# A change to a kernel

A Trainium2 kernel in Tile for eight cores. Each change is traced through the code before it is run; then its result is given, and at the end why.

## The inputs

From the reference program:

~~~python
D_MODEL = 1024
BATCH = 1
SEQ = 1024
DEPTH = 1
CHUNK = 64
D_MIX = D_MODEL
D_CONV = D_MIX // 2
CONV_GROUPS = 8
CONV_WIDTH = 31
HEAD_DIM = 64
N_HEADS = (D_MIX - D_CONV) // HEAD_DIM
N_KV = 2
GROUP = N_HEADS // N_KV
WINDOW = 128
WINDOW_CHUNKS = WINDOW // CHUNK
IN_COLS = 2 * D_CONV + N_HEADS * HEAD_DIM + 2 * N_KV * HEAD_DIM
N_EXPERTS = 32
TOP_K = 4
D_FF = D_MODEL
SWIGLU_LIMIT = 7.0
SWIGLU_ALPHA = 1.702
EXPERT_BLOCK = 128
EPS = 1e-5
kernel_name = "hybrid_conformer_swa_sink_moe_block"
_drawn_inputs = setup_float32
def setup_float32(seed: int = 0) -> dict:
    key = jax.random.key(0)
    ks = jax.random.split(key, 20)
    f32 = jnp.float32
    nrm = lambda k, shape, s: jax.random.normal(k, shape, f32) * s
    return {
        "x": nrm(ks[0], (BATCH, SEQ, D_MODEL), 1.0),
        "norm1_g": 1.0 + nrm(ks[1], (D_MODEL,), 0.02),
        "w_in": nrm(ks[2], (D_MODEL, IN_COLS), D_MODEL ** -0.5),
        "conv_w": nrm(ks[3], (CONV_WIDTH, D_CONV), CONV_WIDTH ** -0.5),
        "conv_b": nrm(ks[4], (D_CONV,), 0.02),
        "conv_ln_g": 1.0 + nrm(ks[5], (D_CONV,), 0.02),
        "conv_ln_b": nrm(ks[6], (D_CONV,), 0.02),
        "q_norm_g": 1.0 + nrm(ks[7], (HEAD_DIM,), 0.02),
        "k_norm_g": 1.0 + nrm(ks[8], (HEAD_DIM,), 0.02),
        "sinks": nrm(ks[9], (N_HEADS,), 1.0),
        "w_out": nrm(ks[10], (D_MIX, D_MODEL), D_MIX ** -0.5),
        "norm2_g": 1.0 + nrm(ks[11], (D_MODEL,), 0.02),
        "router_w": nrm(ks[12], (D_MODEL, N_EXPERTS), D_MODEL ** -0.5),
        "router_b": nrm(ks[13], (N_EXPERTS,), 0.01),
        "w1": nrm(ks[14], (N_EXPERTS, D_MODEL, 2 * D_FF), D_MODEL ** -0.5),
        "b1": nrm(ks[15], (N_EXPERTS, 2 * D_FF), 0.02),
        "w2": nrm(ks[16], (N_EXPERTS, D_FF, D_MODEL), D_FF ** -0.5),
        "b2": nrm(ks[17], (N_EXPERTS, D_MODEL), 0.02),
    }
def setup_float32(seed=0):
    import zlib
    import numpy as np
    out = dict(_drawn_inputs(seed))
    spreads = {}
    factors = {'q_norm_g': 6.055, 'k_norm_g': 3.577, 'sinks': 4.121, 'b1': 5.498, 'b2': 6.289}
    for name, (base, spread) in spreads.items():
        noise = np.random.default_rng([zlib.crc32(name.encode()), seed]).standard_normal(out[name].shape)
        drawn = base * np.exp(spread * noise) if base else spread * noise
        out[name] = __import__('jax').numpy.asarray(drawn.astype(out[name].dtype))
    for name, factor in factors.items():
        out[name] = (out[name] * factor).astype(out[name].dtype)
    return out
def setup_inputs():
    return {k: jnp.asarray(v).astype(jnp.bfloat16) for k, v in setup_float32(0).items()}
~~~

## The kernel

This version passes the check below. Parts that the changes do not touch are left out, as marked.

~~~python
import numpy as np
import ml_dtypes
import concourse.bass as bass
from concourse import mybir
from concourse.libnrt import PhysicalAddress, get_dma_mask_from_physical
from concourse.replica_groups import logical_to_physical_core_id
BF = mybir.dt.bfloat16
F32 = mybir.dt.float32
U32 = mybir.dt.uint32
I32 = mybir.dt.int32
ET = mybir.EngineType
AF = mybir.ActivationFunctionType
OP = mybir.AluOpType
AX = mybir.AxisListType
GROUPS = [list(range(8))]
EPS = 1e-5
W = 32
NE = 4
def input_shard_spec():
    return {}
def kernel(tc, ins, outs):
    nc = tc.nc
    out = outs[0]
    PS = bass.MemoryType.PSUM
    V, S, P, T, G = nc.vector, nc.scalar, nc.sync, nc.tensor, nc.gpsimd
# ... lines 26 to 41 left out
    with ExitStack() as es:
        big = es.enter_context(tc.tile_pool(name="big", bufs=1))
        wk = es.enter_context(tc.tile_pool(name="wk", bufs=1))
        pa = es.enter_context(tc.tile_pool(name="pa", bufs=5, space=PS))
        pcp = es.enter_context(tc.tile_pool(name="pcp", bufs=1, space=PS))
        pt = es.enter_context(tc.tile_pool(name="pt", bufs=2, space=PS))
        def bank():
            return pa.tile([128, 512], F32, name="bank")
        def tbank():
            return pt.tile([128, 1024], BF, name="tbank")
        es.enter_context(tc.manual_schedule(engines={ET.PE, ET.Activation, ET.DVE, ET.SP}))
        front = es.enter_context(ExitStack())
        front.enter_context(tc.manual_schedule(engines={ET.Pool}))
# ... lines 55 to 57 left out
        F = 2 * K48
        D = 3 * K48
        M = 3 * K48 + 32768
        r0 = [R0]
        def early(shape, dtype, name):
            n = int(np.prod(shape[1:])) * (4 if dtype in (F32, U32, I32) else 2)
            t = big.tile(shape, dtype, name=name, offset=r0[0])
            r0[0] += (n + 31) // 32 * 32
            assert r0[0] <= R0 + 8192
            return t
        xb = big.tile([128, 1024], BF, name="xb", offset=M)
        xa = big.tile([128, 1024], BF, name="xa", offset=F + 30720)
        w_qkv = [big.tile([128, 2, 768], BF, name=f"w_qkv{i}", offset=F + 3072 * i) for i in range(4)]
        w_cv = [big.tile([128, 4, 1024], BF, name=f"w_cv{i}", offset=F + 12288 + 8192 * i) for i in range(2)]
        w_o = [big.tile([128, 4, 1024], BF, name=f"w_o{i}", offset=F + 32768 + 8192 * i) for i in range(2)]
        win = ins["w_in"].rearrange("(k p) f -> p k f", p=128)
        wout = ins["w_out"].rearrange("(k p) f -> p k f", p=128)
        cb = wk.tile([128, 512], BF, name="cb")
        ident, tri, iota, ones = cb[:, 0:128], cb[:, 128:256], cb[:, 256:288], cb[:, 384:512]
# ... lines 77 to 79 left out
        S.dma_start(out=cb[:], in_=c_bf[:])
        S.dma_start(out=w_qkv[0][:], in_=win[:, 0:2, 1024:1792])
        S.dma_start(out=rowsA[0:8, :], in_=ins["norm1_g"][:].rearrange("(r c) -> r c", c=128))
        S.dma_start(out=rowsB[:], in_=ins["conv_w"][:, :].flatten().rearrange("(r c) -> r c", c=128))
        P.dma_start(out=xb[:], in_=ins["x"][0, bass.ds(pid * 128, 128), :])
        hoff = (pid * 128 + 960) % 1024
        P.dma_start(out=xa[0:64, :], in_=ins["x"][0, bass.ds(hoff, 64), :])
        P.dma_start(out=xa[64:128, :], in_=ins["x"][0, bass.ds(pid * 128, 64), :])
        flag = wk.tile([64, 1], F32, name="flag")
# ... lines 89 to 91 left out
        P.dma_start(out=flag[:], in_=c_fl[bass.ds(pid, 1), :, :].rearrange("o p f -> (o p) f"))
        P.dma_start(out=mrow[:], in_=c_mk[bass.ds(pid, 1), :])
        for i in range(2):
            P.dma_start(out=w_cv[i][:], in_=win[:, 4 * i:4 * i + 4, 0:1024])
        G.dma_start(out=rowsA[8:16, :], in_=ins["norm2_g"][:].rearrange("(r c) -> r c", c=128))
        G.dma_start(out=rowsA[16:80, :], in_=ins["b1"][bass.ds(pidg * 4, 4), :].rearrange("e (r c) -> (e r) c", c=128))
        G.dma_start(out=rowsA[80:81, 0:64], in_=ins["q_norm_g"][:].rearrange("(r c) -> r c", r=1))
        G.dma_start(out=rowsA[81:82, 0:64], in_=ins["k_norm_g"][:].rearrange("(r c) -> r c", r=1))
# ... lines 100 to 105 left out
        G.dma_start(out=cvb[:], in_=ins["conv_b"][:].rearrange("(r c) -> r c", r=1))
        lngb = big.tile([128, 2, 512], BF, name="lngb", offset=M + 14336)
        G.dma_start(out=lngb[:, 0, :], in_=ins["conv_ln_g"][:].rearrange("(r c) -> r c", r=1).partition_broadcast(128))
        G.dma_start(out=lngb[:, 1, :], in_=ins["conv_ln_b"][:].rearrange("(r c) -> r c", r=1).partition_broadcast(128))
        rwt = early([128, 8, 32], BF, "rwt")
        G.dma_start(out=rwt[:], in_=ins["router_w"].rearrange("(k p) f -> p k f", p=128))
        rbt = early([128, 32], BF, "rbt")
        G.dma_start(out=rbt[:], in_=ins["router_b"][:].rearrange("(r c) -> r c", r=1).partition_broadcast(128))
        b2t = big.tile([32, 1024], BF, name="b2t", offset=M + 16384)
        G.dma_start(out=b2t[:], in_=ins["b2"][:, :])
# ... lines 116 to 118 left out
        for e in range(NE):
            base = (e % 3) * K48
            w1t.append([big.tile([128, 2048], BF, name=f"w1_{e}_{k}", offset=base + 4096 * k) for k in range(8)])
            w2t.append([big.tile([128, 2, 1024], BF, name=f"w2_{e}_{k}", offset=base + 32768 + 4096 * k) for k in range(4)])
        gate = [None]
        def gated(load):
            if gate[0] is not None:
                tc.add_manual_dep(load.ins, gate[0].ins.name,
                                  mybir.DependencyInfo(mybir.DependencyClass.Sync, mybir.DependencyReason.DATA),
                                  reason="the exchange goes before the later experts' weights")
        def load_w1(e, ks=range(8)):
            src1 = ins["w1"][bass.ds(pid * 4 + e, 1)].rearrange("o (k p) f -> p (o k) f", p=128)
            for k in ks:
                gated(P.dma_start(out=w1t[e][k][:], in_=src1[:, k, :]))
        def load_w2(e):
            src2 = ins["w2"][bass.ds(pid * 4 + e, 1)].rearrange("o (k p) f -> p (o k) f", p=128)
            for k in range(4):
                gated(P.dma_start(out=w2t[e][k][:], in_=src2[:, 2 * k:2 * k + 2, :]))
        load_w1(0)
        load_w2(0)
        load_w1(1, range(4))
        nhalf = wk.tile([128, 16], F32, name="nhalf")
        V.memset(nhalf[:], -0.5)
        onesf = big.tile([128, 128], F32, name="onesf", offset=D + 32256)
        V.memset(onesf[:], 1.0)
        identf = early([128, 128], F32, "identf")
        V.tensor_copy(identf[:], ident)
        oi = wk.tile([1, 9, 4], I32, name="oi")
        V.memset(oi[:], 0)
        xls, xgs, sgs = [], [], []
        for lst, nme in ((xls, "xl"), (xgs, "xg"), (sgs, "sg")):
            for i in range(3 if nme == "xl" else 2):
                t = wk.tile([128, 256], BF, name=f"{nme}{i}")
                V.memset(t[:], 0.0)
                lst.append(t)
        yc = wk.tile([128, 2, 4, 256], BF, name="yc")
        V.memset(yc[:], 0.0)
        vA = wk.tile([128, 82], F32, name="vA")
        vB = early([128, 124], BF, "vB")
        g1m = wk.tile([128, 8], F32, name="g1m")
        uh = big.tile([128, 8, 192], BF, name="uh", offset=R1)
        ul = big.tile([128, 8, 192], BF, name="ul", offset=R1 + 3072)
        uc = big.tile([128, 8, 160], BF, name="uc", offset=R1 + 6144)
        junk = big.tile([128, 1024], BF, name="junk", offset=F + 28672)
# ... lines 163 to 173 left out
        tg = pcp.tile([128, 512], F32, name="pc")
        T.matmul(tg[:, 0:8], lhsT=rowsA[0:8, :], rhs=ident[0:8, 0:8], start=True, stop=True)
        V.tensor_scalar(out=g1m[:], in0=tg[:, 0:8], scalar1=-1.0, scalar2=None, op0=OP.add)
# ... lines 177 to 181 left out
        S.activation(out=uh[:, :, 0:64], in_=t3, func=AF.Copy)
        g1b = g1m[:].unsqueeze(2)
        V.tensor_tensor(out=ul[:, 0:4, 64:192], in0=uh[:, 0:4, 64:192], in1=g1b[:, 0:4].to_broadcast([128, 4, 128]), op=OP.mult)
        V.tensor_tensor(out=ul[:, 4:8, 64:192], in0=uh[:, 4:8, 64:192], in1=g1b[:, 4:8].to_broadcast([128, 4, 128]), op=OP.mult)
        V.tensor_tensor(out=ul[:, :, 0:64], in0=uh[:, :, 0:64], in1=g1b.to_broadcast([128, 8, 64]), op=OP.mult)
        V.tensor_copy(vB[:], tb1[:, 512:636])
        V.tensor_tensor(out=uc[:], in0=uh[:, :, 32:192], in1=ul[:, :, 32:192], op=OP.add)
        e2 = wk.tile([128, 2], F32, name="e2")
        ms = wk.tile([128, 2], F32, name="ms")
        rab = wk.tile([128, 2], F32, name="rab")
        for i, src in ((1, xb), (0, xa)):
            S.activation(out=junk[:], in_=src[:], func=AF.Square, accum_out=ms[:, i:i + 1])
        V.tensor_scalar(out=ms[:], in0=ms[:], scalar1=1.0 / 1024, scalar2=EPS, op0=OP.mult, op1=OP.add)
        V.tensor_scalar(out=e2[:], in0=ms[:], scalar1=64 * EPS, scalar2=None, op0=OP.mult)
        G.tensor_tensor(out=rab[:], in0=ms[:], in1=nhalf[:, 0:2], op=OP.pow)
        ra, rb = rab[:, 0:1], rab[:, 1:2]
        diag = big.tile([128, 4, 31, 128], BF, name="diag", offset=D)
# ... lines 199 to 202 left out
        def taps(eng, ct, t0):
            tn = min(4, 31 - t0)
            if eng is S:
                for t in range(t0, t0 + tn):
                    S.activation(out=diag[:, ct, t, :], in_=ident, func=AF.Copy, scale=vBf[:, t * 4 + ct:t * 4 + ct + 1])
                return
            eng.tensor_tensor(out=diag[:, ct, t0:t0 + tn, :], in0=ident.unsqueeze(1).to_broadcast([128, tn, 128]),
                              in1=vB3[:, ct, t0:t0 + tn].unsqueeze(2).to_broadcast([128, tn, 128]), op=OP.mult)
        dgb = big.tile([128, 128], F32, name="dgb", offset=D + 31744)
# ... lines 212 to 218 left out
        V.tensor_scalar(out=dgb[:], in0=identf[:], scalar1=rb, scalar2=0.5, op0=OP.mult, op1=OP.mult)
        V.tensor_scalar(out=dga[:], in0=identf[0:64, 0:64], scalar1=ra[0:64, :], scalar2=0.5, op0=OP.mult, op1=OP.mult)
        V.tensor_scalar(out=dga[:], in0=dga[:], scalar1=flag[:], scalar2=None, op0=OP.mult)
# ... lines 222 to 227 left out
        for c in range(4):
            for grp in range(2):
                for i, u in enumerate((uh, ul)):
                    for kk in range(2):
                        k = 2 * c + kk
                        f = dict(start=(i == 0 and k == 0), stop=(i == 1 and k == 7))
                        if grp == 0:
                            T.matmul(pskB[:, 0:256], lhsT=u[:, k, 64:192], rhs=w_qkv[c][:, kk, 512:768], **f)
                            T.matmul(pskA[:, 0:256], lhsT=u[:, k, 0:128], rhs=w_qkv[c][:, kk, 512:768], **f)
                        else:
                            T.matmul(psq[:, 0:512], lhsT=u[:, k, 64:192], rhs=w_qkv[c][:, kk, 0:512], **f)
        tbv = tbank()
        T.transpose(tbv[:, 0:82], rowsA[:], ident[0:82, 0:82])
        V.tensor_copy(vA[:], tbv[:, 0:82])
        g2T = vA[:, 8:16]
        gqk = wk.tile([64, 1], F32, name="gqk")
        V.tensor_scalar(out=gqk[:], in0=vA[0:64, 80:81], scalar1=vA[0:64, 81:82], scalar2=8.0, op0=OP.mult, op1=OP.mult)
        sinkf = early([128, 4], F32, "sinkf")
        V.tensor_copy(sinkf[:], sinkr[:])
        b1l = wk.tile([128, 64], F32, name="b1l")
        V.tensor_scalar(out=b1l[:], in0=vA[:, 16:80], scalar1=1.0, scalar2=None, op0=OP.add)
        pb = pcp.tile([128, 512], F32, name="pc")
        T.matmul(pb[:, 32:160], lhsT=onesf[:], rhs=dgb[:], start=True, stop=True)
        T.matmul(pb[:, 0:32], lhsT=onesf[0:64, :], rhs=dga[:, 32:64], start=True, stop=True)
        rbh = early([128, 160], F32, "rbh")
        S.activation(out=rbh[:], in_=pb[:, 0:160], func=AF.Copy)
        ssq = wk.tile([128, 12], F32, name="ssq")
        sq = big.tile([128, 512], F32, name="sq", offset=M + 12288)
        sq2 = big.tile([128, 256], F32, name="sq2", offset=R1 + 15104)
        rq = wk.tile([128, 12], F32, name="rq")
        qn = big.tile([128, 8, 64], F32, name="qn", offset=R1 + 9984)
        kn = big.tile([128, 2, 2, 64], F32, name="kn", offset=R1 + 12032)
        S.activation(out=sq2[:, 0:128], in_=pskA[:, 0:128], func=AF.Square)
        S.activation(out=sq2[:, 128:256], in_=pskB[:, 0:128], func=AF.Square)
        V.tensor_reduce(out=ssq[:, 8:12], in_=sq2[:].rearrange("p (h d) -> p h d", d=64), axis=AX.X, op=OP.add)
        k3 = ssq[:, 8:12].rearrange("p (i g) -> p i g", i=2)
        V.tensor_tensor(out=k3, in0=k3, in1=e2[:].unsqueeze(2).to_broadcast([128, 2, 2]), op=OP.add)
        G.tensor_tensor(out=rq[:, 8:12], in0=ssq[:, 8:12], in1=nhalf[:, 0:4], op=OP.pow)
        S.activation(out=sq[:], in_=psq[:, 0:512], func=AF.Square)
        V.tensor_reduce(out=ssq[:, 0:8], in_=sq[:].rearrange("p (h d) -> p h d", d=64), axis=AX.X, op=OP.add)
        V.tensor_scalar(out=ssq[:, 0:8], in0=ssq[:, 0:8], scalar1=e2[:, 1:2], scalar2=None, op0=OP.add)
        G.tensor_tensor(out=rq[:, 0:8], in0=ssq[:, 0:8], in1=nhalf[:, 0:8], op=OP.pow)
        for p in onG[9:]:
            taps(G, *p)
        vv = []
        for i, (ps, r) in enumerate(((pskA, ra), (pskB, rb))):
            t = early([128, 2, 2, 64], BF, f"v{i}")
            S.activation(out=t[:], in_=ps[:, 128:256].rearrange("p (g d) -> p g d", g=2).unsqueeze(2).to_broadcast([128, 2, 2, 64]),
                         func=AF.Copy, scale=r)
            vv.append(t)
        for i, ps in enumerate((pskA, pskB)):
            V.tensor_tensor(out=kn[:, i], in0=ps[:, 0:128].rearrange("p (h d) -> p h d", d=64),
                            in1=rq[:, 8 + 2 * i:10 + 2 * i].unsqueeze(2).to_broadcast([128, 2, 64]), op=OP.mult)
        z = big.tile([128, 4, 160], BF, name="z", offset=R1 + 8704)
        kT = big.tile([64, 2, 2, 128], F32, name="kT", offset=R1 + 4096)
        qT = big.tile([64, 2, 8, 64], F32, name="qT", offset=R1)
        rb2 = rbh[:].unsqueeze(1).to_broadcast([128, 2, 160])
        gss = [big.tile([128, 2, 160], F32, name=f"gs{cp}", offset=F + 9216 + 1280 * cp) for cp in range(2)]
        def conv_in(cp):
            pv, pg = bank(), bank()
            for part, ps in ((1, pg), (0, pv)):
                for c2 in range(2):
                    col = part * 512 + (cp * 2 + c2) * 128
                    for k in range(8):
                        T.matmul(ps[:, c2 * 160:(c2 + 1) * 160], lhsT=w_cv[k // 4][:, k % 4, col:col + 128], rhs=uc[:, k, :],
                                 start=(k == 0), stop=(k == 7))
            return pv, pg
        def gate_a(cp, pg):
            V.tensor_tensor(out=gss[cp][:], in0=pg[:, 0:320].rearrange("p (c t) -> p c t", c=2), in1=rb2, op=OP.mult)
            S.activation(out=gss[cp][:], in_=gss[cp][:], func=AF.Tanh)
        def gate_b(cp, pv):
            V.scalar_tensor_tensor(out=gss[cp][:], in0=gss[cp][:], scalar=1.0, in1=rb2, op0=OP.add, op1=OP.mult)
            V.tensor_tensor(out=z[:, cp * 2:cp * 2 + 2, :], in0=gss[cp][:], in1=pv[:, 0:320].rearrange("p (c t) -> p c t", c=2), op=OP.mult)
        pv0, pg0 = conv_in(0)
        gate_a(0, pg0)
        V.tensor_tensor(out=qn[:], in0=psq[:, 0:512].rearrange("p (h d) -> p h d", d=64),
                        in1=rq[:, 0:8].unsqueeze(2).to_broadcast([128, 8, 64]), op=OP.mult)
# ... lines 305 to 309 left out
        S.activation(out=kT[:].rearrange("p a g c -> p (a g c)"), in_=tk[0:64, 0:512], func=AF.Copy, scale=gqk[:])
        for hh in range(2):
# ... lines 312 to 322 left out
        mx = wk.tile([128, 2, 4], F32, name="mx")
        nmx = wk.tile([128, 2, 4], F32, name="nmx")
        den = wk.tile([128, 2, 4], F32, name="den")
        esk = wk.tile([128, 2, 4], F32, name="esk")
        ex = big.tile([128, 2, 4, 128], BF, name="ex", offset=R1 + 13056)
        pn = big.tile([128, 2, 4, 128], BF, name="pn", offset=R1 + 6144)
        pT = big.tile([128, 2, 4, 128], BF, name="pT", offset=R1 + 9984)
        mixT = big.tile([128, 8, 128], BF, name="mixT", offset=M + 2048)
# ... lines 331 to 348 left out
        V.tensor_tensor(out=rwf[:], in0=rwt[:], in1=g2T.unsqueeze(2).to_broadcast([128, 8, 32]), op=OP.mult)
# ... lines 350 to 353 left out
        st = wk.tile([128, 4, 6], F32, name="st")
        mv = wk.tile([128, 2], F32, name="mv")
        rl = wk.tile([128, 1], F32, name="rl")
        pc = pcp.tile([128, 512], F32, name="pc")
        def conv(ct):
            acc = pc[:, ct * 128:(ct + 1) * 128] if ct < 3 else pc3[:, 0:128]
            T.matmul(acc, lhsT=ones[0:1, :], rhs=cvb[:, ct * 128:(ct + 1) * 128], start=True, stop=False)
            for tap in range(31):
                T.matmul(acc, lhsT=z[:, ct, 2 + tap:130 + tap], rhs=diag[:, ct, tap, :],
                         start=False, stop=(tap == 30))
# ... lines 364 to 374 left out
        V.bn_stats(out=st[:, 3, :], in_=pc3[:, 0:128])
        V.bn_aggr(out=mv[:], in_=st[:])
        V.tensor_scalar(out=rl[:], in0=mv[:, 1:2], scalar1=EPS, scalar2=None, op0=OP.add)
        G.tensor_tensor(out=rl[:], in0=rl[:], in1=nhalf[:, 0:1], op=OP.pow)
# ... lines 379 to 393 left out
        y1 = big.tile([128, 512], F32, name="y1", offset=F)
        th = big.tile([128, 512], F32, name="th", offset=F + 2048)
        zs = big.tile([128, 512], BF, name="zs", offset=F + 4096)
        hv = [(slice(0, 384), pc[:, 0:384]), (slice(384, 512), pc3[:, 0:128])]
        for v_, src in hv:
            V.scalar_tensor_tensor(out=y1[:, v_], in0=src, scalar=mv[:, 0:1], in1=lngb[:, 0, v_], op0=OP.subtract, op1=OP.mult)
        hv = [slice(0, 256), slice(256, 512)]
        for v_ in hv:
            V.scalar_tensor_tensor(out=y1[:, v_], in0=y1[:, v_], scalar=rl[:], in1=lngb[:, 1, v_], op0=OP.mult, op1=OP.add)
            S.activation(out=th[:, v_], in_=y1[:, v_], func=AF.Tanh, scale=0.5)
        for i, v_ in enumerate(hv):
            V.scalar_tensor_tensor(out=zs[:, v_], in0=th[:, v_], scalar=1.0, in1=y1[:, v_], op0=OP.add, op1=OP.mult)
            tbz = tbank()
            for c2 in range(2):
                ct = 2 * i + c2
                T.transpose(tbz[:, c2 * 128:(c2 + 1) * 128], zs[:, ct * 128:(ct + 1) * 128], ident)
            S.activation(out=mixT[:, 2 * i:2 * i + 2, :].rearrange("p a b -> p (a b)"), in_=tbz[:, 0:256], func=AF.Copy, scale=0.5)
        for k in range(4):
            for n in range(2):
                T.matmul(ph[n][:], lhsT=mixT[:, k, :], rhs=w_o[0][:, k, n * 512:(n + 1) * 512], start=False, stop=(k == 3))
        h = big.tile([128, 1024], F32, name="h", offset=M + 4096)
        hT = big.tile([128, 8, 128], F32, name="hT", offset=F + 5120)
        vn = big.tile([128, 1024], BF, name="vn", offset=M + 8192)
        vcols = [slice(0, 512), slice(512, 768), slice(768, 1024)]
        vall = [big.tile([128, 8, v_.stop - v_.start], BF, name=f"vall{v_.start}", offset=D + 16 * v_.start) for v_ in vcols]
        msg = wk.tile([128, 32], BF, name="msg")
        msga = wk.tile([128, 8, 32], BF, name="msga")
        front.close()
        gb = es.enter_context(ExitStack())
        cc = gb.enter_context(tc.collective(replica_groups=GROUPS, shared_outs=[t[:] for t in vall] + [msga[:]], sems=4))
        def to_all(i, dst, src):
            inc = cc.remote_dma_broadcast_einops(dst, src, remote_sem=cc.sems[i], repeat="R p f -> S p R f")
            cc.wait_inc(cc.sems[i], inc, acquire=[dst])
        ss2 = wk.tile([128, 2], F32, name="ss2")
        r2 = wk.tile([128, 1], F32, name="r2")
        for n in range(2):
            V.tensor_copy(h[:, n * 512:(n + 1) * 512], ph[n][:])
            m = 1 - n
            S.activation(out=junk[:, m * 512:(m + 1) * 512], in_=ph[m][:], func=AF.Square, accum_out=ss2[:, m:m + 1])
        V.tensor_tensor(out=r2[:], in0=ss2[:, 0:1], in1=ss2[:, 1:2], op=OP.add)
        V.tensor_scalar(out=r2[:], in0=r2[:], scalar1=1.0 / 1024, scalar2=EPS, op0=OP.mult, op1=OP.add)
        G.tensor_tensor(out=r2[:], in0=r2[:], in1=nhalf[:, 0:1], op=OP.pow)
        for n in range(2):
            ps = bank()
            for k in range(4):
                T.transpose(ps[:, k * 128:(k + 1) * 128], h[:, (n * 4 + k) * 128:(n * 4 + k + 1) * 128], identf[:])
            dst = hT[:, n * 4:(n + 1) * 4, :].rearrange("p a b -> p (a b)")
            if n == 0:
                V.tensor_copy(dst, ps[:])
                V.tensor_scalar(out=vn[:, 0:512], in0=h[:, 0:512], scalar1=r2[:], scalar2=None, op0=OP.mult)
            else:
                S.activation(out=dst, in_=ps[:], func=AF.Copy)
                S.activation(out=vn[:, 512:1024], in_=h[:, 512:1024], func=AF.Copy, scale=r2[:])
        for i in range(2):
            to_all(i, vall[i][:], vn[:, vcols[i]])
        pl = bank()
        for k in range(8):
            T.matmul(pl[:, 0:32], lhsT=hT[:, k, :], rhs=rwf[:, k, :], start=(k == 0), stop=(k == 7))
        lg = early([128, 32], F32, "lg")
        V.scalar_tensor_tensor(out=lg[:], in0=pl[:, 0:32], scalar=r2[:], in1=rbt[:], op0=OP.mult, op1=OP.add)
        m8 = early([128, 8], F32, "m8")
        V.max(out=m8[:], in_=lg[:])
        i8 = early([128, 8], U32, "i8")
        V.max_index(out=i8[:], in_max=m8[:], in_values=lg[:])
        i8f = early([128, 8], F32, "i8f")
        V.tensor_copy(i8f[:], i8[:])
        oh = early([128, 32, 4], F32, "oh")
        V.tensor_tensor(out=oh[:], in0=iota.unsqueeze(2).to_broadcast([128, 32, 4]),
                        in1=i8f[:, 0:4].unsqueeze(1).to_broadcast([128, 32, 4]), op=OP.is_equal)
        mskb = early([128, 32], BF, "mskb")
        with nc.allow_low_precision("0 or 1"):
            V.tensor_reduce(out=mskb[:], in_=oh[:], axis=AX.X, op=OP.add)
        pr = bank()
        T.matmul(pr[:, 0:32], lhsT=tri, rhs=mskb[:], start=True, stop=True)
        rk = early([128, 32], F32, "rk")
        V.tensor_scalar(out=rk[:], in0=mskb[:], scalar1=-1000.0, scalar2=1000.0, op0=OP.mult, op1=OP.add)
        gate[0] = V.tensor_tensor(out=msg[:], in0=rk[:], in1=pr[:, 0:32], op=OP.add)
        to_all(3, msga[:], msg[:])
        to_all(2, vall[2][:], vn[:, vcols[2]])
        gb.close()
        ge = early([128, 32], F32, "ge")
        nm = wk.tile([128, 1], F32, name="nm")
        V.tensor_scalar(out=nm[:], in0=m8[:, 0:1], scalar1=-1.0, scalar2=None, op0=OP.mult)
        S.activation(out=ge[:], in_=lg[:], func=AF.Exp, bias=nm[:])
        gm = early([128, 32], F32, "gm")
        gs = wk.tile([128, 1], F32, name="gsum")
        V.scalar_tensor_tensor(out=gm[:], in0=ge[:], scalar=1.0, in1=mskb[:], op0=OP.mult, op1=OP.mult, accum_out=gs[:])
        V.reciprocal(out=gs[:], in_=gs[:])
        gt = wk.tile([128, 32], BF, name="gt")
        V.tensor_scalar(out=gt[:], in0=gm[:], scalar1=gs[:], scalar2=None, op0=OP.mult)
        XC = 3 * K48 + 16384
        spot = [XC]
        def late(shape, dtype, name):
            n = int(np.prod(shape[1:])) * (4 if dtype in (F32, U32, I32) else 2)
            t = big.tile(shape, dtype, name=name, offset=spot[0])
            spot[0] += (n + 31) // 32 * 32
            assert spot[0] <= XC + 16384
            return t
        key = late([1, 32], F32, "key")
        pcnt = bank()
        T.matmul(pcnt[0:1, 0:32], lhsT=ones[:, 0:1], rhs=mskb[:], start=True, stop=True)
        V.scalar_tensor_tensor(out=key[:], in0=pcnt[0:1, 0:32], scalar=float(W), in1=cb[0:1, 257:289], op0=OP.is_gt, op1=OP.mult)
        top = late([1, 16], F32, "top")
        ov = late([1, 18], I32, "ov")
        V.max(out=top[:, 0:8], in_=key[:])
        V.tensor_copy(ov[:, 0:1], top[:, 0:1])
        worst = nc.values_load(ov[0:1, 0:1], min_val=0, max_val=32, skip_runtime_bounds_check_because="1 + an expert's index, or 0")
        WX = 128 - W
        with tc.If(worst > 0):
# ... lines 503 to 510 left out
            with tc.For_i(0, times, 1) as it:
# ... lines 512 to 514 left out
                wa = [big.tile([128, 2048], BF, name=f"wa{k}", offset=F + 4096 * k) for k in range(8)]
                wb = [big.tile([128, 2, 1024], BF, name=f"wb{k}", offset=F + 32768 + 4096 * k) for k in range(4)]
                b1r = late([16, 128], BF, "b1r")
                P.dma_start(out=b1r[:], in_=ins["b1"][bass.ds(ex_, 1), :].rearrange("o (r c) -> (o r) c", c=128))
                srca = ins["w1"][bass.ds(ex_, 1)].rearrange("o (k p) f -> p (o k) f", p=128)
                srcb = ins["w2"][bass.ds(ex_, 1)].rearrange("o (k p) f -> p (o k) f", p=128)
                for k in range(8):
                    P.dma_start(out=wa[k][:], in_=srca[:, k, :])
                for k in range(4):
                    P.dma_start(out=wb[k][:], in_=srcb[:, 2 * k:2 * k + 2, :])
                tb = tbank()
                T.transpose(tb[:, 0:16], b1r[:], ident[0:16, 0:16])
                b1x = late([128, 16], F32, "b1x")
                V.tensor_copy(b1x[:], tb[:, 0:16])
                V.tensor_scalar(out=b1x[:, 8:16], in0=b1x[:, 8:16], scalar1=1.0, scalar2=None, op0=OP.add)
                pk = late([128, WX], BF, "pk")
                V.tensor_tensor(out=pk[:], in0=cb[:, 256 + W:384], in1=msg[:, bass.ds(ex_, 1)].to_broadcast([128, WX]), op=OP.is_equal)
                pkg = late([128, WX], BF, "pkg")
                V.tensor_tensor(out=pkg[:], in0=pk[:], in1=gt[:, bass.ds(ex_, 1)].to_broadcast([128, WX]), op=OP.mult)
                xx = late([128, 8, WX], BF, "xx")
                for hh in range(2):
                    ps = bank()
                    for k in range(4):
                        T.matmul(ps[:, k * WX:(k + 1) * WX], lhsT=vn[:, (hh * 4 + k) * 128:(hh * 4 + k + 1) * 128], rhs=pk[:], start=True, stop=True)
                    V.tensor_tensor(out=xx[:, hh * 4:hh * 4 + 4, :], in0=ps[:, 0:4 * WX].rearrange("p (k w) -> p k w", k=4),
                                    in1=g2T[:, hh * 4:hh * 4 + 4].unsqueeze(2).to_broadcast([128, 4, WX]), op=OP.mult)
                ax = late([128, 8, WX], BF, "ax")
                xgx, xlx, sgx = (late([128, WX], BF, n_) for n_ in ("xgx", "xlx", "sgx"))
                for j in range(8):
                    ps = bank()
                    for part in range(2):
                        for k in range(8):
                            T.matmul(ps[:, part * 256:part * 256 + WX], lhsT=wa[k][:, part * 1024 + j * 128:part * 1024 + (j + 1) * 128],
                                     rhs=xx[:, k, :], start=(k == 0), stop=(k == 7))
                    V.tensor_scalar(out=xgx[:], in0=ps[:, 0:WX], scalar1=b1x[:, j:j + 1], scalar2=7.0, op0=OP.add, op1=OP.min)
                    S.activation(out=sgx[:], in_=xgx[:], func=AF.Sigmoid, scale=1.702)
                    V.tensor_scalar(out=xlx[:], in0=ps[:, 256:256 + WX], scalar1=b1x[:, 8 + j:9 + j], scalar2=8.0, op0=OP.add, op1=OP.min)
                    V.scalar_tensor_tensor(out=xlx[:], in0=xlx[:], scalar=-6.0, in1=xgx[:], op0=OP.max, op1=OP.mult)
                    V.tensor_tensor(out=ax[:, j, :], in0=sgx[:], in1=xlx[:], op=OP.mult)
                tb = tbank()
                T.transpose(tb[0:WX, 0:128], pkg[:], ident)
                ct_ = late([WX, 128], BF, "ct_")
                S.activation(out=ct_[:], in_=tb[0:WX, 0:128], func=AF.Copy)
                yx = late([WX, 1024], BF, "yx")
                for n in range(2):
                    ps = bank()
                    for j in range(8):
                        T.matmul(ps[0:WX, :], lhsT=ax[:, j, :], rhs=wb[j // 2][:, j % 2, n * 512:(n + 1) * 512], start=(j == 0), stop=(j == 7))
                    S.activation(out=yx[:, n * 512:(n + 1) * 512], in_=ps[0:WX, :], func=AF.Copy)
                    ps = bank()
                    T.matmul(ps[:], lhsT=ct_[:], rhs=yx[:, n * 512:(n + 1) * 512], start=True, stop=True)
                    V.tensor_tensor(out=h[:, n * 512:(n + 1) * 512], in0=ps[:], in1=h[:, n * 512:(n + 1) * 512], op=OP.add)
        load_w1(1, range(4, 8))
        load_w2(1)
        load_w1(2)
        load_w2(2)
        sel = big.tile([128, 32, W], BF, name="sel", offset=M + 10240)
        V.tensor_tensor(out=sel[:], in0=iota.unsqueeze(1).to_broadcast([128, 32, W]),
                        in1=msg[:].unsqueeze(2).to_broadcast([128, 32, W]), op=OP.is_equal)
        cT = big.tile([128, 8, 8, 16], BF, name="cT", offset=M + 2048)
        sel4 = sel[:].rearrange("p (R e) (h r) -> p h e R r", e=4, h=2)
        gth3 = gt[:].rearrange("p (R e) -> p e R", e=4)
        for hh in range(2):
            V.tensor_tensor(out=cT[:, hh * 4:(hh + 1) * 4, :, :], in0=sel4[:, hh],
                            in1=gth3.unsqueeze(3).to_broadcast([128, 4, 8, 16]), op=OP.mult)
        cmb = big.tile([128, 8, 128], BF, name="cmb", offset=M)
        tb = tbank()
        for f in range(8):
            T.transpose(tb[:, f * 128:(f + 1) * 128], cT[:, f, :, :].rearrange("p a b -> p (a b)"), ident)
        S.activation(out=cmb[:].rearrange("p a b -> p (a b)"), in_=tb[:], func=AF.Copy)
        gT = wk.tile([32, 128], BF, name="gT")
        tb = tbank()
        T.transpose(tb[0:32, 0:128], gt[:], ident)
        S.activation(out=gT[:], in_=tb[0:32, 0:128], func=AF.Copy)
        xc = [big.tile([128, 8, 256], BF, name=f"xc{e}", offset=XC + 4096 * e) for e in range(NE)]
        actc = big.tile([128, 8, 256], BF, name="actc", offset=M + 8192)
        ys = big.tile([128, 2, 4, 2, 8, 16], BF, name="ys", offset=M + 12288)
        for e in range(NE):
            V.memset(xc[e][:, :, 0:16], 0.0)
        mlt = wk.tile([128, 8, 4], BF, name="mlt")
        pick = wk.tile([128, NE, 8, W], BF, name="pick")
        def own(n, e=0):
            return msga[:, :, bass.ds(pidv * 4 + e, n)]
        def offsets():
            V.tensor_scalar(out=mlt[:], in0=own(4), scalar1=float(W), scalar2=None, op0=OP.is_lt)
            po = bank()
            for s in range(8):
                T.matmul(po[0:1, 4 * s:32].rearrange("p (a b) -> p a b", b=4), lhsT=ones[:, 0:1],
                         rhs=mlt[:, s, :].unsqueeze(1).to_broadcast([128, 8 - s, 4]), start=(s == 0), stop=(s == 7))
            V.tensor_copy(oi[:, 1:8, :].rearrange("p a b -> p (a b)"), po[0:1, 0:28])
            V.tensor_scalar(out=oi[:, 8, :], in0=po[0:1, 28:32], scalar1=16.0, scalar2=None, op0=OP.max)
        def pick_one(e):
            V.tensor_tensor(out=pick[:, e], in0=iota.unsqueeze(1).to_broadcast([128, 8, W]),
                            in1=own(1, e).to_broadcast([128, 8, W]), op=OP.is_equal)
        bounds = dict(min_val=0, max_val=256 - W, skip_runtime_bounds_check_because="sums of at most 7 counts clamped to 32")
        nb = dict(min_val=16, max_val=256, skip_runtime_bounds_check_because="sum of 8 counts clamped to 32")
        PEt, At, Vt = ET.PE, ET.Activation, ET.DVE
        offs, sr = {}, {}
        ysends = []
        def dyn(ap, et, e):
            return ap.shape_from_register(sr[et, e])
        def load_offs(e):
            _, offs[e] = nc.values_load_multi_w_load_instructions(oi[0:1, 0:8, e], engines=[Vt], **bounds)
        def vtok(s, k):
            i = 0 if k < 4 else k // 2 - 1
            c = k * 128 - vcols[i].start
            return vall[i][:, s, c:c + 128]
        def gather_mm(e, s0):
            ps = bank()
            for i in range(2):
                for k in range(8):
                    T.matmul(ps[:, i * 256 + k * 32:i * 256 + (k + 1) * 32], lhsT=vtok(s0 + i, k),
                             rhs=pick[:, e, s0 + i, :], start=True, stop=True)
            return ps
        def gather_out(e, s0, ps):
            for i in range(2):
                V.tensor_tensor(out=xc[e][:, :, bass.ds(offs[e][s0 + i], W)], in0=ps[:, i * 256:(i + 1) * 256].rearrange("p (k w) -> p k w", k=8),
                                in1=g2T.unsqueeze(2).to_broadcast([128, 8, W]), op=OP.mult)
        def spread(e, half, srcs):
            for s in srcs:
                V.tensor_copy(ys[:, half, :, :, s, :],
                              yc[:, half, :, bass.ds(offs[e][s], W)].rearrange("p k (h r) -> p k h r", h=2))
        def w1_mm(e, j):
            ps = bank()
            for part in range(2):
                col = part * 1024 + j * 128
                for k in range(8):
                    T.matmul(dyn(ps[:, part * 256:(part + 1) * 256], PEt, e), lhsT=w1t[e][k][:, col:col + 128],
                             rhs=dyn(xc[e][:, k, :], PEt, e), start=(k == 0), stop=(k == 7))
            return ps
        def act_a(e, j, ps):
            bc = 16 + e * 16 + j
            V.tensor_scalar(out=dyn(xgs[j % 2][:], Vt, e), in0=dyn(ps[:, 0:256], Vt, e), scalar1=vA[:, bc:bc + 1], scalar2=7.0, op0=OP.add, op1=OP.min)
            S.activation(out=dyn(xls[j % 3][:], At, e), in_=dyn(ps[:, 256:512], At, e), func=AF.Identity, bias=b1l[:, e * 16 + 8 + j:e * 16 + 9 + j])
        def act_b(e, j):
            xl, xg, sg = xls[j % 3], xgs[j % 2], sgs[j % 2]
            S.activation(out=sg[:], in_=xg[:], func=AF.Sigmoid, scale=1.702)
            V.tensor_scalar(out=xl[:], in0=xl[:], scalar1=8.0, scalar2=-6.0, op0=OP.min, op1=OP.max)
            V.tensor_tensor(out=xl[:], in0=xl[:], in1=xg[:], op=OP.mult)
        def act_c(e, j):
            V.tensor_tensor(out=actc[:, j, :], in0=sgs[j % 2][:], in1=xls[j % 3][:], op=OP.mult)
        def give_back(e, cols=slice(0, 1024), sem=None):
            sem = cc.sems[e if sem is None else sem]
            inc = cc.remote_dma_broadcast_einops(yr[e][:, :, cols], ysends[e][:, :, cols], remote_sem=sem,
                                                 rearrange="R (S r) f c -> S (R r) f c")
            cc.wait_inc(sem, inc, acquire=[yr[e][:, :, cols]])
        if True:
            offsets()
            pick_one(0)
            load_offs(0)
            for eng, et in ((V, Vt), (T, PEt), (S, At)):
                _, nv = nc.values_load_multi_w_load_instructions(oi[0:1, 8, :], engines=[et], **nb)
                for e in range(NE):
                    eng.move_shape([eng.shape_register(e)], [[(1, nv[e])]])
# ... lines 669 to 674 left out
            def w2_piece(e, p):
                ps = bank()
                for i in range(2):
                    d = 2 * p + i
# ... lines 679 to 684 left out
                if et == Vt:
                    V.tensor_copy(dst, src)
                else:
                    S.activation(out=dst, in_=src, func=AF.Copy)
            def rows(e, half):
                if half == 0:
                    ysends.append(big.tile([128, 2, 1024], BF, name=f"ysend{e}", offset=XC + 4096 * e))
                tb = tbank()
                for hh in range(2):
                    for k in range(4):
                        T.transpose(tb[:, hh * 512 + k * 128:hh * 512 + (k + 1) * 128],
                                    ys[:, half, k, hh].rearrange("p s r -> p (s r)"), ident)
                S.activation(out=ysends[e][:, :, half * 512:(half + 1) * 512], in_=tb[:].rearrange("p (h c) -> p h c", h=2), func=AF.Copy)
            yr = []
            for e in range(NE):
                for j in range(8):
                    ps = w1_mm(e, j)
                    act_a(e, j, ps)
                    if j > 0:
                        act_b(e, j - 1)
                    if j > 1:
                        act_c(e, j - 2)
                    if j < 2 and e > 0:
                        spread(e - 1, 1, range(4 * j, 4 * j + 4))
                    if j == 1 and e + 1 < NE:
                        pick_one(e + 1)
                    if j == 2 and e + 1 < NE:
                        load_offs(e + 1)
                act_b(e, 7)
                act_c(e, 6)
                act_c(e, 7)
                if e > 0:
                    rows(e - 1, 0)
                    rows(e - 1, 1)
                gps = [gather_mm(e + 1, 2 * i) for i in range(4)] if e + 1 < NE else []
                for p in range(4):
                    if gps:
                        gather_out(e + 1, 2 * p, gps[p])
# ... lines 723 to 728 left out
                if e == 1:
                    every = [big.tile([128, 8, 512], BF, name=f"every{n}", offset=K48 + 16384 + 8192 * n) for n in range(2)]
                    yr = [big.tile([128, 2, 1024], BF, name=f"yr{i}", offset=K48 + 4096 * i) for i in range(NE)]
                if e == 2:
                    rb = es.enter_context(ExitStack())
                    cc = rb.enter_context(tc.collective(replica_groups=GROUPS, shared_outs=[t[:] for t in yr + every], sems=7))
                    give_back(0)
                    give_back(1)
                if e == 3:
                    give_back(2)
            spread(3, 1, range(8))
            for half in range(2):
                rows(3, half)
                give_back(3, slice(half * 512, (half + 1) * 512), 3 + half)
        outv = out[0].rearrange("(r p) f -> p r f", p=128)
        pf = [bank(), bank()]
        obs = []
        for n in range(2):
            T.matmul(pf[n][:], lhsT=gT[:], rhs=b2t[:, n * 512:(n + 1) * 512], start=True, stop=False)
            for e in range(3):
                for hh in range(2):
                    T.matmul(pf[n][:], lhsT=cmb[:, hh * 4 + e, :], rhs=yr[e][:, hh, n * 512:(n + 1) * 512], start=False, stop=False)
        for n in range(2):
            for hh in range(2):
                T.matmul(pf[n][:], lhsT=cmb[:, hh * 4 + 3, :], rhs=yr[3][:, hh, n * 512:(n + 1) * 512], start=False, stop=(hh == 1))
            ob = big.tile([128, 512], BF, name=f"ob{n}", offset=3 * K48 + 1024 * n)
            V.tensor_tensor(out=ob[:], in0=pf[n][:], in1=h[:, n * 512:(n + 1) * 512], op=OP.add)
            obs.append(ob)
            for arm in tc.SwitchCoreId([ET.Pool], n=128):
                rank = arm.logical % 8
                first = arm.logical - rank
                if rank:
                    pa_ = logical_to_physical_core_id(first, 0)
                    to = PhysicalAddress.from_phys(pa_, node_id=arm.node_id_4)
                    cc.remote_dma(every[n][:, rank, :], ob[:], remote_sem=cc.sems[5 + n], pid=to.pnc, routing_id=to.rid,
                                  dma_engine_mask=get_dma_mask_from_physical(arm.pa.phys, to.phys))
                else:
                    total = sum(get_dma_mask_from_physical(logical_to_physical_core_id(first + r, 0), arm.pa.phys).bit_count()
                                for r in range(1, 8))
                    cc.wait_inc(cc.sems[5 + n], total, acquire=[every[n][:]])
        rb.close()
        with tc.If(pid == 0):
# ... lines 771 to 774 left out
~~~

## The check

Each version is built for the chip and then run in the instruction-level simulator with its race detector on. The run must end, and the outputs must be finite and agree with the reference within bounds. A version can fail by a data race, a semaphore race, a deadlock, NaN or inf, wrong values, a read of memory that it has not written, or a refusal by the build. The simulator fills memory that was never written with NaN and refuses most reads of bytes that still belong to an earlier tile. Tile gives a tile its slot at its first write; tiles of one tag take their slots in the order in which the code first writes them, while other ready work may be reordered; a deadlock over slots is found when the kernel is built. The race detector takes semaphore waits and drains, with what follows from them, as order. Queue order serves between TensorE's matmuls and transposes, except in the row-tile case below; on another engine it does not order a compute instruction's write after an earlier compute instruction's read, whatever the distance. It also counts as data races, when nothing orders them, two engines on one PSUM bank and 32-partition quadrant, reads included; two matmuls from different row tiles of one tiling mode into one bank and quadrant; and two Pool instructions in which different Q7 cores both read or both write the same 16 partitions, the cores being counted from each operand's start partition. A wait on an engine's compute instruction covers its earlier compute instructions. Most reads of SBUF or PSUM bytes last written under another tensor's name are refused, padding included.

## Change 1, to the kernel above

~~~diff
--- before.py
+++ after.py
@@ -134,6 +134,8 @@
             src2 = ins["w2"][bass.ds(pid * 4 + e, 1)].rearrange("o (k p) f -> p (o k) f", p=128)
             for k in range(4):
                 gated(P.dma_start(out=w2t[e][k][:], in_=src2[:, 2 * k:2 * k + 2, :]))
+        g2b = big.tile([128, 1024], BF, name="g2b", offset=M + 12288)
+        P.dma_start(out=g2b[:], in_=ins["norm2_g"][:].rearrange("(r c) -> r c", r=1).partition_broadcast(128))
         load_w1(0)
         load_w2(0)
         load_w1(1, range(4))
@@ -418,12 +420,11 @@
         vall = [big.tile([128, 8, v_.stop - v_.start], BF, name=f"vall{v_.start}", offset=D + 16 * v_.start) for v_ in vcols]
         msg = wk.tile([128, 32], BF, name="msg")
         msga = wk.tile([128, 8, 32], BF, name="msga")
-        front.close()
         gb = es.enter_context(ExitStack())
         cc = gb.enter_context(tc.collective(replica_groups=GROUPS, shared_outs=[t[:] for t in vall] + [msga[:]], sems=4))
+        to_wait = []
         def to_all(i, dst, src):
-            inc = cc.remote_dma_broadcast_einops(dst, src, remote_sem=cc.sems[i], repeat="R p f -> S p R f")
-            cc.wait_inc(cc.sems[i], inc, acquire=[dst])
+            to_wait.append((cc.sems[i], cc.remote_dma_broadcast_einops(dst, src, remote_sem=cc.sems[i], repeat="R p f -> S p R f"), dst))
         ss2 = wk.tile([128, 2], F32, name="ss2")
         r2 = wk.tile([128, 1], F32, name="r2")
         for n in range(2):
@@ -440,10 +441,10 @@
             dst = hT[:, n * 4:(n + 1) * 4, :].rearrange("p a b -> p (a b)")
             if n == 0:
                 V.tensor_copy(dst, ps[:])
-                V.tensor_scalar(out=vn[:, 0:512], in0=h[:, 0:512], scalar1=r2[:], scalar2=None, op0=OP.mult)
             else:
                 S.activation(out=dst, in_=ps[:], func=AF.Copy)
-                S.activation(out=vn[:, 512:1024], in_=h[:, 512:1024], func=AF.Copy, scale=r2[:])
+            v_ = slice(n * 512, (n + 1) * 512)
+            V.scalar_tensor_tensor(out=vn[:, v_], in0=h[:, v_], scalar=r2[:], in1=g2b[:, v_], op0=OP.mult, op1=OP.mult)
         for i in range(2):
             to_all(i, vall[i][:], vn[:, vcols[i]])
         pl = bank()
@@ -470,6 +471,8 @@
         gate[0] = V.tensor_tensor(out=msg[:], in0=rk[:], in1=pr[:, 0:32], op=OP.add)
         to_all(3, msga[:], msg[:])
         to_all(2, vall[2][:], vn[:, vcols[2]])
+        for sem, inc, dst in to_wait:
+            cc.wait_inc(sem, inc, acquire=[dst])
         gb.close()
         ge = early([128, 32], F32, "ge")
         nm = wk.tile([128, 1], F32, name="nm")
@@ -536,8 +539,7 @@
                     ps = bank()
                     for k in range(4):
                         T.matmul(ps[:, k * WX:(k + 1) * WX], lhsT=vn[:, (hh * 4 + k) * 128:(hh * 4 + k + 1) * 128], rhs=pk[:], start=True, stop=True)
-                    V.tensor_tensor(out=xx[:, hh * 4:hh * 4 + 4, :], in0=ps[:, 0:4 * WX].rearrange("p (k w) -> p k w", k=4),
-                                    in1=g2T[:, hh * 4:hh * 4 + 4].unsqueeze(2).to_broadcast([128, 4, WX]), op=OP.mult)
+                    V.tensor_copy(xx[:, hh * 4:hh * 4 + 4, :], ps[:, 0:4 * WX].rearrange("p (k w) -> p k w", k=4))
                 ax = late([128, 8, WX], BF, "ax")
                 xgx, xlx, sgx = (late([128, WX], BF, n_) for n_ in ("xgx", "xlx", "sgx"))
                 for j in range(8):
@@ -564,6 +566,7 @@
                     ps = bank()
                     T.matmul(ps[:], lhsT=ct_[:], rhs=yx[:, n * 512:(n + 1) * 512], start=True, stop=True)
                     V.tensor_tensor(out=h[:, n * 512:(n + 1) * 512], in0=ps[:], in1=h[:, n * 512:(n + 1) * 512], op=OP.add)
+        front.close()
         load_w1(1, range(4, 8))
         load_w2(1)
         load_w1(2)
@@ -575,17 +578,8 @@
         sel4 = sel[:].rearrange("p (R e) (h r) -> p h e R r", e=4, h=2)
         gth3 = gt[:].rearrange("p (R e) -> p e R", e=4)
         for hh in range(2):
-            V.tensor_tensor(out=cT[:, hh * 4:(hh + 1) * 4, :, :], in0=sel4[:, hh],
+            G.tensor_tensor(out=cT[:, hh * 4:(hh + 1) * 4, :, :], in0=sel4[:, hh],
                             in1=gth3.unsqueeze(3).to_broadcast([128, 4, 8, 16]), op=OP.mult)
-        cmb = big.tile([128, 8, 128], BF, name="cmb", offset=M)
-        tb = tbank()
-        for f in range(8):
-            T.transpose(tb[:, f * 128:(f + 1) * 128], cT[:, f, :, :].rearrange("p a b -> p (a b)"), ident)
-        S.activation(out=cmb[:].rearrange("p a b -> p (a b)"), in_=tb[:], func=AF.Copy)
-        gT = wk.tile([32, 128], BF, name="gT")
-        tb = tbank()
-        T.transpose(tb[0:32, 0:128], gt[:], ident)
-        S.activation(out=gT[:], in_=tb[0:32, 0:128], func=AF.Copy)
         xc = [big.tile([128, 8, 256], BF, name=f"xc{e}", offset=XC + 4096 * e) for e in range(NE)]
         actc = big.tile([128, 8, 256], BF, name="actc", offset=M + 8192)
         ys = big.tile([128, 2, 4, 2, 8, 16], BF, name="ys", offset=M + 12288)
@@ -614,7 +608,7 @@
         def dyn(ap, et, e):
             return ap.shape_from_register(sr[et, e])
         def load_offs(e):
-            _, offs[e] = nc.values_load_multi_w_load_instructions(oi[0:1, 0:8, e], engines=[Vt], **bounds)
+            _, offs[e] = nc.values_load_multi_w_load_instructions(oi[0:1, 0:8, e], engines=[Vt, At], **bounds)
         def vtok(s, k):
             i = 0 if k < 4 else k // 2 - 1
             c = k * 128 - vcols[i].start
@@ -628,8 +622,11 @@
             return ps
         def gather_out(e, s0, ps):
             for i in range(2):
-                V.tensor_tensor(out=xc[e][:, :, bass.ds(offs[e][s0 + i], W)], in0=ps[:, i * 256:(i + 1) * 256].rearrange("p (k w) -> p k w", k=8),
-                                in1=g2T.unsqueeze(2).to_broadcast([128, 8, W]), op=OP.mult)
+                dst, src = xc[e][:, :, bass.ds(offs[e][s0 + i], W)], ps[:, i * 256:(i + 1) * 256].rearrange("p (k w) -> p k w", k=8)
+                if s0 % 4 == 0:
+                    V.tensor_copy(dst, src)
+                else:
+                    S.activation(out=dst, in_=src, func=AF.Copy)
         def spread(e, half, srcs):
             for s in srcs:
                 V.tensor_copy(ys[:, half, :, :, s, :],
@@ -650,6 +647,8 @@
             xl, xg, sg = xls[j % 3], xgs[j % 2], sgs[j % 2]
             S.activation(out=sg[:], in_=xg[:], func=AF.Sigmoid, scale=1.702)
             V.tensor_scalar(out=xl[:], in0=xl[:], scalar1=8.0, scalar2=-6.0, op0=OP.min, op1=OP.max)
+        def act_m(e, j):
+            xl, xg = xls[j % 3], xgs[j % 2]
             V.tensor_tensor(out=xl[:], in0=xl[:], in1=xg[:], op=OP.mult)
         def act_c(e, j):
             V.tensor_tensor(out=actc[:, j, :], in0=sgs[j % 2][:], in1=xls[j % 3][:], op=OP.mult)
@@ -657,7 +656,10 @@
             sem = cc.sems[e if sem is None else sem]
             inc = cc.remote_dma_broadcast_einops(yr[e][:, :, cols], ysends[e][:, :, cols], remote_sem=sem,
                                                  rearrange="R (S r) f c -> S (R r) f c")
-            cc.wait_inc(sem, inc, acquire=[yr[e][:, :, cols]])
+            return lambda: cc.wait_inc(sem, inc, acquire=[yr[e][:, :, cols]])
+        wmb = bank()
+        for i in range(10):
+            T.matmul(wmb[:], lhsT=ident, rhs=cb[:], start=True, stop=True)
         if True:
             offsets()
             pick_one(0)
@@ -704,6 +706,8 @@
                         act_b(e, j - 1)
                     if j > 1:
                         act_c(e, j - 2)
+                    if j > 0:
+                        act_m(e, j - 1)
                     if j < 2 and e > 0:
                         spread(e - 1, 1, range(4 * j, 4 * j + 4))
                     if j == 1 and e + 1 < NE:
@@ -712,7 +716,18 @@
                         load_offs(e + 1)
                 act_b(e, 7)
                 act_c(e, 6)
+                act_m(e, 7)
                 act_c(e, 7)
+                if e == 0:
+                    cmb = big.tile([128, 8, 128], BF, name="cmb", offset=M)
+                    tb = tbank()
+                    for f in range(8):
+                        T.transpose(tb[:, f * 128:(f + 1) * 128], cT[:, f, :, :].rearrange("p a b -> p (a b)"), ident)
+                    S.activation(out=cmb[:].rearrange("p a b -> p (a b)"), in_=tb[:], func=AF.Copy)
+                    gT = wk.tile([32, 128], BF, name="gT")
+                    tb = tbank()
+                    T.transpose(tb[0:32, 0:128], gt[:], ident)
+                    S.activation(out=gT[:], in_=tb[0:32, 0:128], func=AF.Copy)
                 if e > 0:
                     rows(e - 1, 0)
                     rows(e - 1, 1)
@@ -732,14 +747,15 @@
                 if e == 2:
                     rb = es.enter_context(ExitStack())
                     cc = rb.enter_context(tc.collective(replica_groups=GROUPS, shared_outs=[t[:] for t in yr + every], sems=7))
-                    give_back(0)
-                    give_back(1)
+                    back = [give_back(0), give_back(1)]
                 if e == 3:
-                    give_back(2)
+                    back.append(give_back(2))
             spread(3, 1, range(8))
             for half in range(2):
                 rows(3, half)
-                give_back(3, slice(half * 512, (half + 1) * 512), 3 + half)
+                back.append(give_back(3, slice(half * 512, (half + 1) * 512), 3 + half))
+            for wait in back:
+                wait()
         outv = out[0].rearrange("(r p) f -> p r f", p=128)
         pf = [bank(), bank()]
         obs = []
~~~

### Trace

1. Hunks in order.
 - g2b: new tile [128,1024] BF in `big` at M+12288, filled by a sync-queue DMA from norm2_g before load_w1(0).
 - front.close() moves from before the first collective to after the tc.If. to_all collects waits in `to_wait`.
 - vn: both halves become a V.scalar_tensor_tensor with in1=g2b.
 - The waits for cc.sems 0, 1, 3, 2 come in one loop before gb.close().
 - Overflow loop: xx becomes a plain copy out of PSUM.
 - cT moves from V to G. cmb and gT move into the expert loop at e == 0.
 - load_offs loads on DVE and Activation. gather_out becomes a copy, on V for s0 = 0, 4 and on S for s0 = 2, 6.
 - act_b splits into act_b and act_m. give_back returns its wait as a lambda. Ten matmuls write a bank `wmb`. The waits gather in `back`.

2. g2b's bytes. Shape [128,1024] BF is 2048 bytes per partition, so g2b holds M+12288 to M+14336. Other printed tiles near it:
 - vn: M+8192 to M+10240. sel: 32*32*2 = 2048, M+10240 to M+12288. Neither touches it.
 - lngb: 2*512*2 = 2048, M+14336 to M+16384. It begins where g2b ends.
 - ys: 2*4*2*8*16*2 = 4096, M+12288 to M+16384. It overlaps, but is written in the expert loop, after the last read of g2b.
 - `sq = big.tile([128, 512], F32, name="sq", offset=M + 12288)`: 512*4 = 2048, M+12288 to M+14336. This is exactly g2b's range.
 Question: are the two lifetimes disjoint?

3. Lifetimes. g2b is first written by `P.dma_start(out=g2b[:], ...)`, ahead of load_w1(0) on the sync queue, with no input from any engine. Its only readers are the two `V.scalar_tensor_tensor(out=vn[:, v_], ..., in1=g2b[:, v_], ...)` in the loop after r2. sq is written by `S.activation(out=sq[:], in_=psq[:, 0:512], func=AF.Square)` and read by the V.tensor_reduce into ssq[:, 0:8]. In code order: g2b written, sq written, sq read, g2b read. The lifetimes nest, so they are not disjoint.

4. What Tile does with that. A tile takes its place at its first write and holds it until a release that depends on all its accessors. g2b's DMA is ready from the start, so g2b holds the range. The Square into sq must then wait for g2b's release, which needs both vn instructions. Does the vn instruction depend on sq? The printed chain: sq -> ssq[:, 0:8] -> rq[:, 0:8] (G pow) -> qn. The attention lines that follow are partly left out, but order on manually scheduled engines suffices. DVE is under manual_schedule, and the tensor_reduce of sq stands before the vn instructions on it. The reduce needs the Square, the Square needs the range, and the range needs the vn instructions, which stand behind the reduce. That is a cycle.

5. Could another order avoid it? If sq took the range first, g2b's DMA would wait for sq's release and the cycle would vanish. But SP is also manually scheduled; the DMA stands before load_w1(0) and waits for nothing else, while the Square needs psq, thus the loads, the transposes and 8 matmuls with u = uh and 8 with ul. The DMA is ready far earlier, and the code writes it first. The cycle stands. If placement were not enforced, the Square would overwrite norm2_g's bytes and the vn read would be a read of bytes last written under sq's name, refused in its turn. Either way the version fails.

6. Deferred waits. to_wait holds (sems[0], sems[1], sems[3], sems[2]), each with its own inc and dst. One semaphore per broadcast, each waited once: no two increments can satisfy one wait. All four waits stand before gb.close() and before vtok or own() reads vall and msga. In give_back, `sem` and `inc` are locals of each call, so the lambdas do not share them; `cc` is the second collective throughout. The five semaphores 0..4 stay distinct, and the `back` loop runs before the pf matmuls read yr. Closed.

7. vn now carries norm2_g. The receivers drop the g2T factor in gather_out, and xx drops it also, so each path applies g once. The router uses rwf with g2T and hT from h, not vn, so it is unaffected. Operands: h (F32) and g2b (BF) in SBUF, r2 a [128,1] scalar; legal for VectorE. The values close.

8. cT on G: sel4, gth3 and cT are all SBUF, so the PSUM ban does not apply. Each Pool instruction writes all partitions from 0, each core its own 16. sel comes from V and gt from V, cross-engine, which Tile orders by semaphore. cT (M+2048 to M+4096) is printed over mixT, last read by the ph matmuls. Closed.

9. cmb at M to M+2048 is now written after e == 0's act_c. xb's printed reads there are far earlier. Its first printed reader is the pf loop at the end. gT is written once, also before pf. tbank has two slots, and each new tile is evacuated by the following S.activation. Closed on the printed lines.

10. gather_out, e+1 = 1: gps[0] s0 = 0 on V, gps[1] s0 = 2 on S, gps[2] on V, gps[3] on S. Each ps is its own bank, and one engine reads one bank. The W-wide destinations overlap by design, each later source overwriting the former's zero tail; V and S accesses to one xc tile are ordered by Tile's tracking. offs now is loaded for At too. The first gather for e = 0 is in left-out lines. Nothing printed contradicts it.

11. act_m: for j = 1, act_b(0) clamps xls[0], act_m(0) multiplies by xgs[0]; act_c(0) at j = 2 reads xls[0]. At j = 2, act_a writes xgs[0] after act_m(0). At j = 3, act_a writes xls[0], after act_c(0) in iteration 2. At the end act_m(7) comes before act_c(7). Closed. wmb takes one of five slots, is never read, and reads initialised cb; its release follows its matmuls.

12. Weighing. The one certain fault is g2b laid on sq's exact 2048 bytes with a nested lifetime: the Square waits for the vn reads, and those stand behind the reduce of sq on DVE. It is met at build, before any simulated read. The refused read of step 5 would come only if placement did not hold the Square back, so it ranks second. Forecast: the build finds a deadlock over the place in `big`.

Verdict before the run: it deadlocks (chance of passing: 4 in 100).

### Result

The version deadlocked.

~~~text
concourse.bass_interp.DeadlockException: Deadlock detected!
Tile bank_506 (needed by I-507, InstMatmult from kernel.py::294) is waiting for a slot of tag 'bank' (without tag= or offset=, a tile's tag is its name) of pool 'pa' (bufs=5); all of that tag's slots are held by bank_366, bank_367, bank_368, bank_466, bank_467.
Tile sq_432 (needed by I-442, InstActivation from kernel.py::268) is waiting for a slot of tag 'offset=192512 bytes=2048 bufs=1 align_bytes=32' of pool 'big' (bufs=1); all of that tag's slots are held by g2b_217.
If the tiles on a line above must be live at the same time, raise bufs= for their tag or give some of them another tag.
If tiles on the same bytes must be live at the same time, give one of them other bytes, for example with offset= or a larger ring window.
Core 0, ins I-443, InstTensorReduce from kernel.py::269 deadlocked waiting for instruction I-442, InstActivation from kernel.py::268 to complete in instruction I-443
Core 0, ins I-444, InstTensorScalarPtr from kernel.py::270 deadlocked waiting for instruction I-443, InstTensorReduce from kernel.py::269 to complete in instruction I-444
Core 0, ins I-445, InstTensorTensor from kernel.py::271 deadlocked waiting for instruction I-444, InstTensorScalarPtr from kernel.py::270 to complete in instruction I-445
Core 0, ins I-446, InstTensorTensor from kernel.py::211 deadlocked waiting for instruction I-445, InstTensorTensor from kernel.py::271 to start in instruction I-446
Core 0, ins I-447, InstTensorTensor from kernel.py::211 deadlocked waiting for instruction I-446, InstTensorTensor from kernel.py::211 to start in instruction I-447
Core 0, ins I-448, InstTensorTensor from kernel.py::211 deadlocked waiting for instruction I-447, InstTensorTensor from kernel.py::211 to start in instruction I-448
Core 0, ins I-452, InstTensorTensor from kernel.py::
~~~

## Trying a fix

Steps 2 to 4 of the trace found this fault. I-442, the Square into `sq_432`, waits for the 2048 bytes at 192512 (M + 12288) that `g2b_217` holds; I-443, the reduce, waits behind it. The message is cut later. The repair is to write g2b after sq's last read, keeping its bytes.

~~~diff
--- before.py
+++ after.py
@@ -135,6 +135,4 @@
             for k in range(4):
                 gated(P.dma_start(out=w2t[e][k][:], in_=src2[:, 2 * k:2 * k + 2, :]))
-        g2b = big.tile([128, 1024], BF, name="g2b", offset=M + 12288)
-        P.dma_start(out=g2b[:], in_=ins["norm2_g"][:].rearrange("(r c) -> r c", r=1).partition_broadcast(128))
         load_w1(0)
         load_w2(0)
@@ -421,4 +419,6 @@
         msg = wk.tile([128, 32], BF, name="msg")
         msga = wk.tile([128, 8, 32], BF, name="msga")
+        g2b = big.tile([128, 1024], BF, name="g2b", offset=M + 12288)
+        P.dma_start(out=g2b[:], in_=ins["norm2_g"][:].rearrange("(r c) -> r c", r=1).partition_broadcast(128))
         gb = es.enter_context(ExitStack())
         cc = gb.enter_context(tc.collective(replica_groups=GROUPS, shared_outs=[t[:] for t in vall] + [msga[:]], sems=4))
~~~

The order on the bytes becomes sq written, sq reduced, g2b loaded, g2b read, ys written, so no tile waits for a later one. The sync queue's wait holds back no printed load that the reduce needs. No space is added. The risks are a left-out tile on these bytes that lives past this point, and a fault in the moved Pool schedule or the deferred waits that the deadlock hid. Both look small. Chance of passing: 82 in 100.

The patched version passed the check.

The run confirms that loading g2b after sq's last read removes the deadlock, and that nothing it hid fails the check; the patched version was not run on a chip. The patch cures the fault. It gives up the early load of `g2b`, which now waits on the sync queue for the reduce of sq; the load of `norm2_g` into `rowsA` stays early. Giving one of the two tiles other free bytes would keep the load of `g2b` early. No run tested the other hunks alone.

## Why change 1 failed

The deciding rule is Tile's: a tile gets its slot at its first write, and of tiles placed on overlapping bytes, Tile keeps the first writes in program order, each waiting for the last use of those written earlier. Before the change, the printed tiles on these bytes followed one another: sq was written and reduced, and only the expert loop wrote ys there. No printed tile held the bytes from before sq until after it.

On a chip. The build stops while the instructions are being ordered, so no program exists and nothing reaches a chip.

The trace in hindsight. The forecast was right. Steps 2 to 5 decided it: equal byte ranges, nested lifetimes, and the DVE order that puts the vn reads behind the reduce of sq. The result bears out step 4 on what holds the range and step 5 on which tile takes it first. Step 5's alternative, a refused read if placement did not hold the Square back, was not run. Steps 8 to 10 rested partly on left-out lines, such as the first gather for expert 0. The patched version keeps the deferred waits, `act_m` and the `gather_out` copies, so the closings in steps 6 to 11 agree with its pass.

To carry over. When a change adds an early-loaded, late-read tile at a fixed offset, list every tile that shares those bytes between its load and its last read. Then check whether the new tile's last use waits for a use of any of them, through data, through slots or through the order of a manually scheduled engine.
